# A change to a kernel

A Trainium2 kernel in raw Bass. Each change is traced through the code before it is run; then its result is given, and at the end why.

## The inputs

From the reference program:

~~~python
D_MODEL = 1024
BATCH = 1
SEQ = 512
DEPTH = 2
HEAD_DIM = 64
ROPE_THETA = 500000.0
ROPE_FRAC = 4
EPS = 1e-6
Q_BLOCK = 128
A_WIDTH = D_MODEL // 2
A_GROUPS = 4
A_GDIM = A_WIDTH // A_GROUPS
A_CHUNK = 128
B_HEADS = 8
B_QK_DIM = 32
B_V_DIM = 2 * B_QK_DIM
B_WIDTH = B_HEADS * B_V_DIM
C_WIDTH = D_MODEL // 2
C_KERNEL = 31
D_HEADS = 8
D_KV_GROUPS = 2
D_WIDTH = D_HEADS * HEAD_DIM
CMP_BLOCK = 32
CMP_STRIDE = 16
CMP_HIDDEN = 2 * HEAD_DIM
SLC_BLOCK = 64
SLC_TOPK = 16
WINDOW = 512
MEM_TOKENS = 256
M_HEADS = 4
M_WIDTH = M_HEADS * HEAD_DIM
MIX_WIDTH = A_WIDTH + B_WIDTH + M_WIDTH
EVEN_SPLITS = (A_WIDTH, A_WIDTH, A_WIDTH,
               2 * B_HEADS * B_QK_DIM, 2 * B_HEADS * B_QK_DIM, B_WIDTH, B_WIDTH,
               M_WIDTH, M_WIDTH)
ODD_SPLITS = (C_WIDTH, C_WIDTH, C_WIDTH,
              D_WIDTH, 6 * D_KV_GROUPS * HEAD_DIM, 3 * D_HEADS, D_WIDTH,
              M_WIDTH, M_WIDTH)
EVEN_IN = sum(EVEN_SPLITS)
ODD_IN = sum(ODD_SPLITS)
DEPTH_2 = 1
def setup_inputs(seed=0):
    out = dict(first_inputs(seed))
    for name, value in second_inputs(seed + 1).items():
        if name != "x":
            out[name + "_2"] = value
    return out
def setup_inputs(seed=0):
    import zlib
    import numpy as np
    out = dict(_drawn_inputs(seed))
    spreads = {}
    factors = {'mem_norm': 8.0,
     'l0_a_vnorm': 5.561,
     'l0_b_qnorm': 2.946,
     'l0_b_knorm': 2.867,
     'l0_b_lk1': 3.547,
     'l0_b_lq2': 8.0,
     'l0_b_subln': 3.591,
     'l0_m_qnorm': 8.0,
     'l0_m_knorm': 8.0,
     'l1_c_conv_b': 4.697,
     'l1_c_norm': 3.549,
     'l1_d_qnorm': 8.0,
     'l1_d_knorm': 8.0,
     'l1_d_cmp_pos_k': 8.0,
     'l1_d_cmp_pos_v': 8.0,
     'l1_m_qnorm': 8.0,
     'l1_m_knorm': 8.0,
     'ctx_2': 2.706,
     'ada_b_2': 2.668,
     'norm1_g_2': 5.609,
     'norm2_g_2': 3.759,
     'dn_norm_g_2': 7.281,
     'q_a_norm_g_2': 8.0,
     'kv_a_norm_g_2': 8.0,
     'q_norm_g_2': 8.0,
     'k_norm_g_2': 8.0}
    for name, (base, spread) in spreads.items():
        noise = np.random.default_rng([zlib.crc32(name.encode()), seed]).standard_normal(out[name].shape)
        drawn = base * np.exp(spread * noise) if base else spread * noise
        out[name] = jnp.asarray(drawn.astype(out[name].dtype))
    for name, factor in factors.items():
        out[name] = (out[name] * factor).astype(out[name].dtype)
    return out
~~~

## The kernel

This version passes the check below. Parts that the changes do not touch are left out, as marked.

~~~python
from contextlib import ExitStack
import math
import numpy as np
import concourse.bass as bass
from concourse import mybir
F32 = mybir.dt.float32
ALU = mybir.AluOpType
ACT = mybir.ActivationFunctionType
AX_X = mybir.AxisListType.X
P = 128
D = 1024
KD = D // P
SEQ = 512
TX = SEQ // P
MEM = 256
TM = MEM // P
EPS = 1e-6
SLOT = 4096
SLOTS = 3
# ... lines 20 to 23 left out
    def __init__(self, sem, base):
        self.sem = sem
        self.base = base
# ... lines 27 to 29 left out
    def __init__(self, sem):
        self.sem = sem
        self.count = 0
# ... lines 33 to 36 left out
class Kit:
    def __init__(self, nc, stack):
        self.nc = nc
        self.stack = stack
        self.sems = {}
        self.totals = {}
        self.ps = stack.enter_context(nc.psum_tensor("banks", [P, 8, 512], F32))
        self.dve_step = Steps(self.sem("dve_step"))
        self.act_step = Steps(self.sem("act_step"))
        self.pool_step = Steps(self.sem("pool_step"))
        self.n_names = 0
        self.place = {}
# ... lines 49 to 53 left out
    def counter(self, name, total):
        sem = self.sem(name)
        base = self.totals[name]
        self.totals[name] += total
        return Counter(sem, base)
    def place_constants(self, stack, name, place):
        width = max(at + n for at, n in place.values())
        const = self.sb(stack, name, [P, width])
        self.place |= {k: (const, at, n) for k, (at, n) in place.items()}
        return const
    def part(self, name, tiles=1):
        const, at, n = self.place[name]
        c = const[:, at:at + n]
        return c if tiles == 1 else c.rearrange("p (t n) -> p t n", t=tiles)
    def sb(self, stack, name, shape):
        self.n_names += 1
        return stack.enter_context(self.nc.sbuf_tensor(f"{name}_{self.n_names}", shape, F32))
class WeightStream:
    def __init__(self, kit, stack):
        self.ring = kit.sb(stack, "weight_ring", [P, SLOTS, SLOT])
        self.landed = [kit.sem(f"weights_landed_{s}") for s in range(SLOTS)]
        self.used = kit.sem("weights_used")
        self.plan = []
        self.goal = []
        self.issued = 0
    def _plan(self, nk, nn, parts):
        i = len(self.plan)
        before = self.goal[i - SLOTS] if i >= SLOTS else 0
# ... lines 82 to 84 left out
    def add(self, src, nk, nn):
        return self._plan(nk, nn, [(0, P, src.rearrange("(k p) n -> p k n", p=P))])
    def add_twice(self, src):
        nk = src.shape[0] // 64
        s = src.rearrange("(k p) n -> p k n", p=64)
        return self._plan(nk, src.shape[1], [(0, 64, s), (64, P, s)])
    def chunk(self, i):
        nk, nn, _ = self.plan[i]
        return self.ring[:, i % SLOTS, 0:nk * nn].rearrange("p (k n) -> p k n", k=nk)
    def load_ahead(self, sp, done, ahead=SLOTS):
        while self.issued < min(done + ahead, len(self.plan)):
            i = self.issued
            if i >= SLOTS:
                sp.wait_ge(self.used, i - SLOTS + 1)
            for p0, p1, src in self.plan[i][2]:
                sp.dma_start(self.chunk(i)[p0:p1], src).then_inc(self.landed[i % SLOTS], 16)
            self.issued += 1
    def arrived(self, pe, i):
        pe.wait_ge(self.landed[i % SLOTS], self.goal[i])
class ExpertStream:
    ROOM = 2 * 1408
    def __init__(self, kit, ring, early, a):
        self.kit = kit
# ... lines 108 to 112 left out
        for _ in self.rooms:
            self.count_room()
        self.used = kit.sem("expert_weights_used")
# ... lines 116 to 133 left out
    def chunk(self, i):
        nk, nn, _ = self.plan[i]
        return self.rooms[i % self.slots][:, 0:nk * nn].rearrange("p (k n) -> p k n", k=nk)
    def load_until(self, sp, end):
        for i in range(self.issued, end):
            if i >= self.slots:
                sp.wait_ge(self.used, i - self.slots + 1)
            sp.dma_start(self.chunk(i), self.plan[i][2].rearrange("(p k) n -> p k n", p=P)).then_inc(self.landed[i % self.slots], 16)
        self.issued = max(self.issued, end)
    def arrived(self, pe, i):
        pe.wait_ge(self.landed[i % self.slots], 16 * (i // self.slots + 1))
# ... lines 145 to 154 stand in the diff
            chunks = []
# ... lines 156 to 162 stand in the diff
    nc = kit.nc
    work = []
    for n0, nn, chunks in matrix.groups:
# ... lines 166 to 168 left out
    taken = [kit.counter("taken_dve", len(range(0, total, engines))), kit.counter("taken_act", len(range(1, total, 2)) if engines == 2 else 0)]
    flat = [u for _, us in work for u in us]
    with nc.Block() as block:
# ... lines 172 to 175 left out
        def _(pe):
            first = 0
# ... lines 178 to 199 left out
        def _(dve):
            for u in range(0, total, engines):
                m, cols, _, put = flat[u]
# ... lines 203 to 205 left out
        def _(act):
            for u in (range(1, total, 2) if engines == 2 else ()):
                m, cols, _, put = flat[u]
                act.wait_ge(products.sem, products(u + 1))
                put(act, True, kit.ps[0:m, u % 8, 0:cols]).then_inc(taken[1].sem, 1)
class Beside:
    def __init__(self, kit, stream, work, banks, follows=None):
        self.kit, self.stream, self.banks, self.follows = kit, stream, banks, follows
        self.groups, self.first, u = [], [], 0
        for matrix, units in work:
            self.first.append(u)
            for n0, nn, ((i, _, _),) in matrix.groups:
                us = units(n0, nn)
                self.groups.append((i, u, us, matrix.nk))
                u += len(us)
        self.first.append(u)
        self.flat = [x for _, _, us, _ in self.groups for x in us]
        self.total = u
        self.bank0 = follows.total if follows else 0
        self.last = self.groups[-1][0]
        self.products = kit.counter("products", u)
        self.taken = kit.counter("taken_dve" if follows else "taken_act", u)
    def wait_taken(self, eng, units):
        eng.wait_ge(self.taken.sem, self.taken(units))
    def bank(self, u):
        m, cols, _, _ = self.flat[u]
        return self.kit.ps[0:m, (self.bank0 + u) % self.banks, 0:cols]
    def tensor(self, pe, before=None, halves=None, behind=None):
        kit = self.kit
        for i, first, us, nk in self.groups:
# ... lines 236 to 256 left out
            pe.wait_ge(self.products.sem, self.products(first + len(us)))
            pe.sem_inc(self.stream.used, 1)
    def scalar(self, act, u):
        _, _, _, put = self.flat[u]
        act.wait_ge(self.products.sem, self.products(u + 1))
        put(act, self.bank(u)).then_inc(self.taken.sem, 1)
    def vector(self, dve, u):
# ... lines 264 to 269 stand in the diff
            return kit.nc.scalar.activation(dst, psum, ACT.Copy)
# ... lines 271 to 280 left out
def norm_and_turn(kit, src, tiles, dst, gain, shift=None, rows=None, sync=None, landed=None, roots=None):
    nc = kit.nc
    T = len(tiles)
    nk = src.shape[2] // P
    ng = nk // 4
    with ExitStack() as st:
        sq = kit.sb(st, "squares", [P, src.shape[2]])
        ss = kit.sb(st, "square_sums", [P, T]) if roots is None else roots
        xs = kit.sb(st, "scaled_rows", [P, 2, src.shape[2]]) if rows is None else rows
# ... lines 290 to 294 left out
        turned = kit.counter("turned", T * ng)
        taken = [kit.counter("taken_dve", T * (ng // 2)), kit.counter("taken_act", T * (ng // 2))]
        assert ng == 2
        def take(eng, act, i):
# ... lines 299 to 302 left out
            for q in range(4):
# ... lines 304 to 307 left out
                if act:
                    ins = nc.scalar.activation(out, ps, ACT.Identity, scale=gain[:, k:k + 1],
                                               bias=0.0 if shift is None else shift[:, k:k + 1])
# ... lines 311 to 355 left out
def turn(kit, groups):
    nc = kit.nc
    G = len(groups)
    turned = kit.counter("turned", G)
    taken = [kit.counter("taken_dve", (G + 1) // 2), kit.counter("taken_act", G // 2)]
# ... lines 361 to 397 left out
        turned = kit.counter("probs_turned", U)
        kept = [kit.counter("turned_kept_dve", (U + 1) // 2), kit.counter("turned_kept_act", U // 2)]
        summed = kit.counter("values_summed", U)
# ... lines 401 to 530 left out
def attend_twins(kit, units, groups, compressed=None, room=None, out_room=None):
    nc = kit.nc
    U, G = len(units), len(groups)
# ... lines 534 to 543 left out
        turned = kit.counter("probs_turned", U)
        kept = [kit.counter("turned_kept_dve", U), kit.counter("turned_kept_act", U)]
        summed = kit.counter("values_summed", U)
# ... lines 547 to 651 left out
        elementwise(kit, vector=vector, scalar=scalar, gpsimd=gpsimd, tensor=tensor)
# ... lines 653 to 668 left out
        turned = kit.counter("probs_turned", U)
# ... lines 670 to 673 left out
        kept = [kit.counter("turned_kept_dve", kept_until(0, U - 1)), kit.counter("turned_kept_act", kept_until(1, U - 1))]
        summed = kit.counter("values_summed", U)
# ... lines 676 to 785 left out
        elementwise(kit, vector=vector, scalar=scalar, gpsimd=gpsimd, tensor=tensor)
class CompressedBranch:
    def __init__(self, kit, st, qT, kcT, values, gates, out):
        self.kit, self.qT, self.kcT, self.values, self.gates, self.out = kit, qT, kcT, values, gates, out
        self.p = kit.sb(st, "compressed_probs", [P, TX, 2, 4, 32])
        self.pT = kit.sb(st, "compressed_probs_turned", [P, TX, 2, P])
        self.small = kit.sb(st, "compressed_small", [P, TX, 3, 8])
        self.scored = kit.counter("compressed_scored", TX)
        self.shifted = kit.counter("compressed_shifted", TX)
        self.exps = kit.counter("compressed_exps", TX)
        self.weighted = kit.counter("compressed_weighted", TX)
        self.turned = kit.counter("compressed_turned", TX)
        self.kept = kit.counter("compressed_kept", TX)
        self.summed = kit.counter("compressed_summed", TX)
        self.parked = kit.counter("compressed_parked", TX)
    def seen(self, t):
        return self.p[:, t, :, :, 0:N_CMP]
    def tensor(self, pe):
        kit, nc = self.kit, self.kit.nc
        for t in range(TX):
            for h in range(8):
                b = 64 * (h % 2)
                ins = nc.tensor.matmul(kit.ps[:, 2 * t + h % 2, 32 * (h // 2):32 * (h // 2) + N_CMP], self.qT[b:b + 64, h // 2, t * P:(t + 1) * P],
                                       self.kcT[b:b + 64, h // 4, :], start=True, stop=True)
            ins.then_inc(self.scored.sem, 1)
        for t in range(TX):
            pe.wait_ge(self.weighted.sem, self.weighted(t + 1))
            for par in range(2):
                ins = nc.tensor.transpose(kit.ps[:, 2 * t + par, 0:P], self.p[:, t, par, :, :].rearrange("p h n -> p (h n)"), kit.ident)
            ins.then_inc(self.turned.sem, 1)
        pe.wait_ge(self.kept.sem, self.kept(TX))
        for t in range(TX):
            by_parity = kit.ps[:, 4 + t, :].rearrange("p (h r d) -> p r h d", h=4, r=2)
            for par in range(2):
                ins = nc.tensor.matmul(by_parity[:, par], self.pT[:, t, par, :], self.values, start=(par == 0), stop=(par == 1))
            ins.then_inc(self.summed.sem, 1)
# ... lines 822 to 824 left out
        kit, nc = self.kit, self.kit.nc
        step = kit.dve_step
# ... lines 827 to 853 left out
        kit, nc = self.kit, self.kit.nc
# ... lines 855 to 865 left out
    at = 0
    for src, _, _ in parts:
        n, G, d = src.shape
# ... lines 869 to 873 left out
    return kit.nc.scalar.activation(ms, ms, ACT.Sqrt, bias=kit.eps[0:ms.shape[0], :])
def scale_rows(kit, dve, ms, parts):
    nc = kit.nc
    n, G = parts[0][0].shape[0], sum(src.shape[1] for src, _, _ in parts)
    kit.dve_step(dve, nc.vector.reciprocal(ms[0:n, 0:G], ms[0:n, 0:G]))
    at = 0
    for src, dst, _ in parts:
        n, G, d = src.shape
        ins = nc.vector.tensor_tensor(dst, src, ms[0:n, at:at + G].unsqueeze(2).broadcast_to([n, G, d]), ALU.mult)
# ... lines 883 to 885 left out
        n, G, d = src.shape
        g = gain if len(gain.shape) == 3 else gain.unsqueeze(1).broadcast_to([n, G, d])
        ins = nc.vector.tensor_tensor(dst, dst, g, ALU.mult)
# ... lines 889 to 891 left out
    step = kit.dve_step
# ... lines 893 to 942 left out
    for d, before in (("f", col < row), ("b", col > row)):
# ... lines 944 to 967 left out
    at, place = 0, {}
# ... lines 969 to 1005 left out
def memory_joined(mq_turned, mk_turned, mem_v, group0):
    units = []
    for t in range(TX):
        for f in range(2):
            maps = [(mq_turned[64 * r:64 * r + 64, f, t * P:(t + 1) * P], mk_turned[64 * r:64 * r + 64, f, :]) for r in range(2)]
# ... lines 1011 to 1021 stand in the diff
    m["cmp_k"] = stream.add_twice(a["l1_d_cmp_w1_k"])
    m["cmp_v"] = stream.add_twice(a["l1_d_cmp_w1_v"])
    m["in1_late"] = Matrix(stream, a["l1_w_in"], [(1024, 512), (2816, 24), (2840, 512)], KD)
    m["out1"] = Matrix(stream, a["l1_w_out"], columns(0, D), k_parts=[(4, 4), (8, 2), (0, 4)])
    return m
def elementwise(kit, vector=None, scalar=None, gpsimd=None, tensor=None, sync=None):
# ... lines 1028 to 1039 left out
    groups = []
# ... lines 1041 to 1043 left out
def project_mix(kit, stream, matrix, x, mix, mixT, early, roots, vector, scalar):
    nc = kit.nc
    NK = matrix.nk
    ks = early + [k for k in range(NK) if k not in early]
    NE = len(early)
    R = 6
    total = len(matrix.groups) * TX
    turned = kit.counter("turned", NK)
    kept = kit.counter("turned_kept_act", NK)
    late_ready = kit.counter("late_ready", 1)
    products = kit.counter("products", total)
    taken = kit.counter("taken_dve", total)
    sums = kit.counter("row_sums", TX)
    with ExitStack() as st:
# ... lines 1058 to 1060 left out
        def tensor(pe):
            def turn(i):
                if i >= 2:
                    pe.wait_ge(kept.sem, kept(i - 1))
                for t in range(TX):
                    ins = nc.tensor.transpose(bank(i)[:, t, :], mix[:, t, ks[i] * P:(ks[i] + 1) * P], kit.ident)
                ins.then_inc(turned.sem, 1)
# ... lines 1068 to 1095 left out
        def act_program(act):
            def keep(i):
                act.wait_ge(turned.sem, turned(i + 1))
                nc.scalar.activation(mixT[:, ks[i], :].rearrange("p (t n) -> p t n", t=TX), bank(i), ACT.Copy).then_inc(kept.sem, 1)
# ... lines 1100 to 1104 left out
            for t in range(TX):
                act.wait_ge(taken.sem, taken(total - TX + t + 1))
# ... lines 1107 to 1111 left out
        def dve_program(dve):
            vector(dve)
            dve.sem_inc(late_ready.sem, 1)
            for g, (n0, nn, _) in enumerate(matrix.groups):
                for t in range(TX):
                    u = TX * g + t
                    dve.wait_ge(products.sem, products(u + 1))
                    dst = x[:, t, n0:n0 + nn]
                    nc.vector.tensor_tensor(dst, dst, kit.ps[:, u % R, 0:nn], ALU.add).then_inc(taken.sem, 1)
# ... lines 1121 to 1127 stand in the diff
        mem = spare[:, 0, 0:TM * D].rearrange("p (t d) -> p t d", d=D)
# ... lines 1129 to 1163 stand in the diff
                for dst, src in ((cs[:, :, 0], a["c_2"][0]), (cs[:, :, 1], a["c_ctx_2"]), (ada_b[:, 0:24], a["ada_b_2"][0, 0:3 * D])):
                    sp.dma_start(dst, as_columns(src)).then_inc(c_landed.sem, 16)
                sp.dma_start(ada_b[:, 24:40].rearrange("p (i j) -> p i j", j=2), as_pairs(a["ada_b_2"][0, 3 * D:5 * D])).then_inc(c_landed.sem, 16)
                sp.dma_start(mem[:, :, :], a["mem"][0].rearrange("(t p) d -> p t d", p=P)).then_inc(mem_landed.sem, 16)
                sp.dma_start(x[:, :, :], a["x"][0].rearrange("(t p) d -> p t d", p=P)).then_inc(x_landed.sem, 16)
                sp.dma_start(const[:, :], a["constants"]).then_inc(const_landed.sem, 16)
                for dst, src in ((g_mem, a["mem_norm"]), (g_in, a["l0_norm"])):
# ... lines 1171 to 1184 stand in the diff
            g = 2 * i + (1 if act else 0)
            eng.wait_ge(turned.sem, turned(g + 1))
            for q in range(4):
                k = 4 * (g % 2) + q
                ps, out = kit.ps[:, g % 4, q * P:(q + 1) * P], dst[:, k, t * P:(t + 1) * P]
                if act:
                    ins = nc.scalar.activation(out, ps, ACT.Identity, scale=gain[:, k:k + 1], bias=0.0)
                else:
                    ins = nc.vector.tensor_scalar(out, ps, gain[:, k:k + 1], None, ALU.mult)
# ... lines 1194 to 1200 stand in the diff
                else:
                    act.wait_ge(sums.sem, sums(i))
                if i == TM:
                    act.wait_ge(x_landed.sem, x_landed(16))
                nc.scalar.activation(sq[:, :], rows[i][0], ACT.Square, scale=D ** -0.5, accum_out=ss[:, i:i + 1]).then_inc(sums.sem, 1)
                if i == TM - 1:
                    act.wait_ge(const_landed.sem, const_landed(48))
                    act.wait_ge(sums.sem, sums(TM))
                    root(kit, ss[:, 0:TM]).then_inc(rooted.sem, 1)
            act.wait_ge(sums.sem, sums(R))
# ... lines 1211 to 1223 stand in the diff
                if i >= 3:
                    dve.wait_ge(turned.sem, turned(2 * (i - 2)))
                nc.vector.tensor_scalar(xs[:, i % 3, :], rows[i][0], ss[:, i:i + 1], None, ALU.mult).then_inc(scaled.sem, 1)
            for i in range(R):
                if i in (0, TM):
                    end = TM if i == 0 else R
                    dve.wait_ge(rooted.sem, rooted(1 + (i > 0)))
                    step(dve, nc.vector.reciprocal(ss[:, i:end], ss[:, i:end]))
                scale(i)
# ... lines 1233 to 1242 stand in the diff
                for h in range(2):
                    g = 2 * i + h
                    if g >= 4:
                        pe.wait_ge(taken[g % 2].sem, taken[g % 2]((g - 4) // 2 + 1))
                    for q in range(4):
# ... lines 1248 to 1288 stand in the diff
    step = kit.dve_step
    with ExitStack() as st:
        sb = lambda name, shape: kit.sb(st, name, shape)
        y = sb("projected", [P, TX, 4096])
        mem_kv = sb("memory_kv", [P, TM, 512])
        g_in = sb("gain_in", [P, KD])
# ... lines 1295 to 1303 left out
        pairs = [(vn[:, :], row_bc(a["l0_a_vnorm"])),
# ... lines 1305 to 1310 left out
        U, V, AG, BQ, BK, BV, BG, MQ, MG = 0, 512, 1024, 1536, 2048, 2560, 3072, 3584, 3840
# ... lines 1312 to 1314 left out
        mqT = kit.sb(ts, "mem_queries_turned", [P, 2, SEQ])
# ... lines 1316 to 1322 stand in the diff
            sq = kit.sb(hs, "squares", [P, 1024])
            ms = kit.sb(hs, "mean_squares", [P, TX * 36 + TM * 4 + TX * 4])
# ... lines 1325 to 1330 left out
            summed = kit.counter("turned_kept_dve", 4)
# ... lines 1332 to 1343 left out
            def rows_units(n0, nn):
                def unit(t):
                    def put(act, psum):
                        dst = y[:, t, n0:n0 + nn]
                        if n0 == MQ:
                            nc.scalar.activation(dst[:, 0:256], psum[:, 0:256], ACT.Copy)
                            return nc.scalar.activation(dst[:, 256:512], psum[:, 256:512], ACT.Silu)
                        return nc.scalar.activation(dst, psum, func.get(n0, ACT.Copy))
                    return P, nn, lambda w, j, k: (hT[:, k, t * P:(t + 1) * P], w[:, j, :]), put
                return [unit(t) for t in range(TX)]
# ... lines 1354 to 1361 stand in the diff
                    turns.append(([y[:, t, n0 + f * P:n0 + (f + 1) * P] for t in range(TX)], dst[:, f, :].rearrange("p (t n) -> p t n", t=TX)))
            for f in range(2):
                turns.append(([mem_kv[:, t, f * P:(f + 1) * P] for t in range(TM)], mkT[:, f, :].rearrange("p (t n) -> p t n", t=TM)))
# ... lines 1365 to 1368 left out
            def turn_bank(i):
                srcs = turns[i][0]
                p, w = srcs[0].shape
# ... lines 1372 to 1378 stand in the diff
                        if i >= 2:
                            pe.wait_ge(turns_taken.sem, turns_taken(i - 1))
                        for n, src in enumerate(srcs):
                            ins = nc.tensor.transpose(turn_bank(i)[:, n, :], src, kit.ident[0:src.shape[0], 0:src.shape[0]])
                        ins.then_inc(turned.sem, 1)
                def mix(pe):
                    pe.wait_ge(masked.sem, masked(1))
                    for g in range(4):
                        if g >= 2:
# ... lines 1388 to 1399 stand in the diff
                    if u == first[AG]:
                        act.wait_ge(sums.sem, sums(2))
                        root(kit, ms[:, n_first:]).then_inc(roots.sem, 1)
                    flow.scalar(act, u)
            def vector(dve):
# ... lines 1405 to 1408 left out
                nc.vector.tensor_reduce(lam[:, 0:2], lq[:, 0:2, :], AX_X, ALU.add).then_inc(lam_ready.sem, 1)
# ... lines 1410 to 1412 left out
                flow.wait_taken(dve, first[MQ] + TX)
                mean_squares(kit, dve, sq, ms[:, 0:n_first], parts)
                dve.sem_inc(sums.sem, 1)
                flow.wait_taken(dve, first[V] + TX)
                dve.wait_ge(roots.sem, roots(1))
                mean_squares(kit, dve, sq, ms[:, n_first:], v_parts)
                dve.sem_inc(sums.sem, 1)
# ... lines 1420 to 1423 left out
                dve.sem_inc(rows_ready.sem, 1)
                dve.wait_ge(roots.sem, roots(2))
                scale_rows(kit, dve, ms[:, n_first:], v_parts)
                for i in range(len(turns)):
# ... lines 1428 to 1433 stand in the diff
                    dve.wait_ge(mixed.sem, mixed(g + 1))
                    u = y[:, :, U + g * P:U + (g + 1) * P]
                    ins = nc.vector.scalar_tensor_tensor(u, kit.ps[:, 6 + g % 2, :].rearrange("p (t d) -> p t d", t=TX), bsT[:, g:g + 1], u, ALU.add, ALU.mult)
                    ins.then_inc(summed.sem, 1)
                    dve.wait_ge(summed.sem, summed(g + 1))
# ... lines 1439 to 1475 left out
def second_rows(kit, st, stream, m, hT, memT, at):
    nc = kit.nc
    step = kit.dve_step
    tb, conv_a, conv_y, raw, mem_kv, yc, vc, cw, cwT, cb, posT, w2, dqk, mqk, PAD = (
        at[n] for n in ("tb", "conv_a", "conv_y", "raw", "mem_kv", "yc", "vc", "cw", "cwT", "cb", "posT", "w2", "dqk", "mqk", "PAD"))
    DQ, KV, BGT, DG, MQ, MG = (at[n] for n in ("DQ", "KV", "BGT", "DG", "MQ", "MG"))
# ... lines 1482 to 1511 left out
    def mem_units(n0, nn):
        return [(P, nn, lambda w, j, k, t=t: (memT[:, k, t * P:(t + 1) * P], w[:, j, :]),
                 lambda act, psum, t=t: nc.scalar.activation(mem_kv[:, t, n0:n0 + nn], psum, ACT.Copy)) for t in range(TM)]
    def units(n0, nn):
# ... lines 1516 to 1522 left out
        def rows(t):
# ... lines 1524 to 1531 left out
    flow = Beside(kit, stream, [(m["mem1"], mem_units), (m["in1"], units), (m["in1_late"], units)], 6)
# ... lines 1533 to 1537 left out
    last = gates_in + TX
    turns = []
    for dst, n0, nf in ((at["qT"], DQ, 4), (at["mqT"], MQ, 2)):
# ... lines 1541 to 1550 left out
    turned = kit.counter("turned", len(turns))
# ... lines 1552 to 1665 left out
    elementwise(kit, vector=vector, scalar=scalar, tensor=tensor, sync=sync)
def second_layer(kit, stream, m, a, x, memT, row_roots):
    nc = kit.nc
    step = kit.dve_step
    with ExitStack() as st:
        sb = lambda name, shape: kit.sb(st, name, shape)
# ... lines 1672 to 1677 left out
        g_in = sb("gain_in", [P, KD])
# ... lines 1679 to 1691 left out
        pairs = [(g_in[:, :], as_columns(a["l1_norm"])), (cw[:, :], a["l1_c_conv_w"]), (cb[:, :], as_columns(a["l1_c_conv_b"])),
                 (cn[:, :], row_bc(a["l1_c_norm"])), (dqk[:, 0, :], row_bc(a["l1_d_qnorm"])), (dqk[:, 1, :], row_bc(a["l1_d_knorm"])),
                 (mqk[:, 0, :], row_bc(a["l1_m_qnorm"])), (mqk[:, 1, :], row_bc(a["l1_m_knorm"]))] + pos_pairs
        CG, DQ, KV, BGT, DG, MQ, MG = 0, 512, 1024, 1536, 1560, 2072, 2328
# ... lines 1696 to 1766 left out
CTX = 256
TC = CTX // P
# ... lines 1769 to 1794 left out
    parked = kit.counter("parked", 16 * len(pairs))
# ... lines 1796 to 1801 left out
def second_block(kit, stream, m, a, x, out, place, place3, cols, rows_park, row_roots):
    nc = kit.nc
    step = kit.dve_step
    with ExitStack() as st:
        sb = lambda name, shape: kit.sb(st, name, shape)
        const = kit.place_constants(st, "constants2", place)
        x_park = nc.dram_tensor("x_park", (P, TX, D), F32).ap()
        h_park = nc.dram_tensor("h_park", (P, KD, SEQ), F32).ap()
        s_park = nc.dram_tensor("small_park", (P, TA, N_SMALL), F32).ap()
        y_park = nc.dram_tensor("y_park", (P, TX, D), F32).ap()
# ... lines 1812 to 1835 left out
def second_opening(kit, a, x, const, hT, cwT, gx, g12, cols, scratch, parks, row_roots):
    nc = kit.nc
    step = kit.dve_step
    R = TX + TC
    NT = 3 * HEADS
# ... lines 1841 to 1843 left out
    xs = flat[:, (TC + 1) * D:(TC + 4) * D].rearrange("p (i d) -> p i d", d=D)
    cw = flat[0:5, (TC + 4) * D:(TC + 4) * D + DN_QKV]
    x_park, h_park = parks
    parked = kit.counter("parked", 32)
# ... lines 1848 to 1850 left out
        rows = [(x[:, t, :], CTX + t * P, gx[:, 0, :], cols[:, 0:8, 0]) for t in range(TX)]
# ... lines 1852 to 1858 left out
        turned = kit.counter("turned", 2 * R + NT // 4)
        taken = [kit.counter("taken_dve", R + NT // 8), kit.counter("taken_act", R + NT // 8)]
# ... lines 1861 to 1944 left out
        elementwise(kit, vector=vector, scalar=scalar, tensor=tensor, sync=sync)
# ... lines 1946 to 1948 left out
    step = kit.dve_step
# ... lines 1950 to 1963 left out
        taken = kit.counter("taken_act", 2 * NT + n_small // 2)
# ... lines 1965 to 1989 left out
                    ins = nc.tensor.matmul(kit.ps[:, RING + b, 0:L // 2], kit.part("ones"), sq[:, c % 2, b * (L // 2):(b + 1) * (L // 2)], start=True, stop=True)
# ... lines 1991 to 2085 left out
        elementwise(kit, vector=vector, scalar=scalar, tensor=tensor, sync=sync)
def delta_net(kit, a, qk, v_tok, ab, scratch, o):
    nc = kit.nc
    step = kit.dve_step
    H = HEADS
    with ExitStack() as st:
        sb = lambda name, shape: kit.sb(st, name, shape)
# ... lines 2093 to 2106 left out
        summed = kit.counter("cum_summed", 1)
# ... lines 2108 to 2138 left out
        def tensor(pe):
            pe.wait_ge(asked.sem, asked(2))
            for r, d in enumerate("fb"):
                nc.tensor.matmul(kit.ps[:, 0, r * TA * H:(r + 1) * TA * H], kit.part("tri_" + d), g[:, r, :, :].rearrange("p t h -> p (t h)"), start=True, stop=True)
            for b, name in ((1, "same"), (2, "half0"), (3, "half1")):
                ins = nc.tensor.matmul(kit.ps[:, b, 0:W], kit.part(name), flat(g), start=True, stop=True)
            ins.then_inc(summed.sem, 1)
        elementwise(kit, vector=vector, scalar=scalar, tensor=tensor)
# ... lines 2147 to 2397 left out
        elementwise(kit, tensor=in_turn(0), gpsimd=in_turn(1), scalar=in_turn(2), vector=in_turn(3))
# ... lines 2399 to 2490 left out
            def turn(j):
                if j >= 2:
                    i = j - 2
                    pe.wait_ge(kept[job_side(i)].sem, kept[job_side(i)](kept_jobs(i)))
                for n, src in enumerate(job(j)[0]):
                    ins = nc.tensor.transpose(bank(j)[:, n, :], src, kit.ident)
                ins.then_inc(turned.sem, 1)
# ... lines 2498 to 2541 left out
        def keep(eng, side, j):
            eng.wait_ge(turned.sem, turned(j + 1))
            if side:
                nc.scalar.activation(job(j)[1], bank(j), ACT.Copy).then_inc(kept[1].sem, 1)
            else:
                nc.vector.tensor_copy(job(j)[1], bank(j)).then_inc(kept[0].sem, 1)
# ... lines 2548 to 2698 left out
            def tensor(pe):
                def turn_latents(pe):
                    pe.wait_ge(c_ready.sem, c_ready(1))
                    for i, (srcs, _) in enumerate(turns):
                        if i >= 2:
                            pe.wait_ge(c_taken.sem, c_taken(i - 1))
                        for n, src in enumerate(srcs):
                            ins = nc.tensor.transpose(turn_bank(i)[:, n, :], src, kit.ident)
                        ins.then_inc(turned.sem, 1)
                    pe.wait_ge(c_taken.sem, c_taken(len(turns)))
                pe.wait_ge(turned_rows.sem, turned_rows(16))
                flow.tensor(pe, {first_q: turn_latents})
# ... lines 2711 to 2998 left out
            def tensor(pe):
                pe.wait_ge(aff_ready.sem, aff_ready(1))
                for t in range(TX):
                    ins = nc.tensor.transpose(kit.ps[0:E, 1, t * P:(t + 1) * P], aff[:, t, :], kit.ident)
                ins.then_inc(aff_turned.sem, 1)
                pe.wait_ge(chosen.sem, chosen(1))
                for t in range(TX):
                    ins = nc.tensor.transpose(kit.ps[:, 2, t * E:(t + 1) * E], work[:, t * P:(t + 1) * P], kit.ident[0:E, 0:E])
                ins.then_inc(chosen_turned.sem, 1)
                pe.wait_ge(chosen_rows.sem, chosen_rows(1))
                for t in range(TX):
                    for s in range(t + 1):
                        ins = nc.tensor.matmul(kit.ps[:, 3, t * E:(t + 1) * E], kit.part("upper" if s == t else "ones"), sel[:, s, :], start=(s == 0), stop=(s == t))
                ins.then_inc(counted.sem, 1)
# ... lines 3013 to 3244 left out
~~~

## The check

Each version is built for the chip and then run in the instruction-level simulator with its race detector on. The run must end, and the outputs must be finite and agree with the reference within bounds. A version can fail by a data race, a semaphore race, a deadlock, NaN or inf, wrong values, a read of memory that it has not written, or a refusal by the build. The simulator fills memory that was never written with NaN and refuses most reads of bytes that still belong to an earlier tile.

## Change 1, to the kernel above

~~~diff
--- before.py
+++ after.py
@@ -145,10 +145,11 @@
         return self.chunk(i)
 class Matrix:
     def __init__(self, stream, w, col_groups, k_step=None, k_parts=None):
-        rows = w.shape[0]
-        nk = rows // P
-        self.nk = nk
+        self.nk = w.shape[0] // P
         self.groups = []
+        self.extend(stream, w, col_groups, k_step, k_parts)
+    def extend(self, stream, w, col_groups, k_step=None, k_parts=None):
+        nk = self.nk
         if k_parts is None:
             k_parts = columns(0, nk, k_step)
         for n0, nn in col_groups:
@@ -156,7 +157,8 @@
             for k0, kk in k_parts:
                 chunks.append((stream.add(w[k0 * P:(k0 + kk) * P, n0:n0 + nn], kk, nn), k0, kk))
             self.groups.append((n0, nn, chunks))
-        self.last = self.groups[-1][2][-1][0]
+        if self.groups:
+            self.last = self.groups[-1][2][-1][0]
 def columns(n0, n1, step=512):
     return [(a, min(step, n1 - a)) for a in range(n0, n1, step)]
 def project(kit, stream, matrix, units, engines=2, ahead=SLOTS):
@@ -264,6 +266,68 @@
         _, _, _, put = self.flat[u]
         dve.wait_ge(self.products.sem, self.products(u + 1))
         put(dve, self.bank(u)).then_inc(self.taken.sem, 1)
+class Modulation:
+    def __init__(self, kit, stream, matrix, silu_c, bias, quarters, gate_rows):
+        self.kit, self.stream, self.groups = kit, stream, matrix.groups
+        self.silu_c, self.bias, self.quarters, self.gate_rows = silu_c, bias, quarters, gate_rows
+        G = len(self.groups)
+        self.gates = [g for g, (n0, _, _) in enumerate(self.groups) if n0 // D in (2, 5)]
+        self.last_columns = max(g for g in range(G) if g not in self.gates)
+        self.summed = kit.counter("ada_summed", G)
+        self.kept = kit.counter("ada_kept", G)
+        self.turned = kit.counter("ada_turned", 1)
+        self.row_summed = kit.counter("gate_row_summed", len(self.gates))
+        self.row_kept = kit.counter("gate_row_kept", len(self.gates))
+        self.c_ready = kit.counter("silu_c_ready", 1)
+        self.bias_landed = kit.counter("gate_bias_landed", 32)
+    def product(self, pe, g):
+        kit = self.kit
+        ((i, _, _),) = self.groups[g][2]
+        self.stream.arrived(pe, i)
+        w = self.stream.chunk(i)
+        if g == 0:
+            pe.wait_ge(self.c_ready.sem, self.c_ready(1))
+        if g >= 2:
+            pe.wait_ge(self.kept.sem, self.kept(g - 1))
+        for k in range(KD):
+            r = 32 * (k % 4)
+            ins = kit.nc.tensor.matmul(kit.ps[r:r + 32, 6 + g % 2, :], self.silu_c[:, k, :], w[:, k, :], start=(k < 4), stop=(k >= 4), tile_position=(0, r))
+        ins.then_inc(self.summed.sem, 1)
+    def used(self, pe, g):
+        pe.wait_ge(self.summed.sem, self.summed(g + 1))
+        pe.sem_inc(self.stream.used, 1)
+    def turn(self, pe, g):
+        kit, nc = self.kit, self.kit.nc
+        n0 = self.groups[g][0]
+        pe.wait_ge(self.kept.sem, self.kept(g + 1))
+        if g in self.gates:
+            i = self.gates.index(g)
+            pe.wait_ge(self.bias_landed.sem, self.bias_landed(32))
+            if i:
+                pe.wait_ge(self.row_kept.sem, self.row_kept(i))
+            nc.tensor.matmul(kit.ps[0:2, 5, :], kit.part("sum_quarters"), self.quarters[:, g % 2, :], start=True, stop=False)
+            nc.tensor.matmul(kit.ps[0:2, 5, :], kit.part("ones")[0:1, 0:2], self.gate_rows[:, i, :], start=False, stop=True).then_inc(self.row_summed.sem, 1)
+            return
+        for f in range(4):
+            c = n0 // P + f
+            at = slice(f * P, (f + 1) * P) if c < 24 else slice(f // 2 * 2 * P + f % 2, (f // 2 + 1) * 2 * P, 2)
+            ins = nc.tensor.matmul(kit.ps[:, 4, 256 + 2 * c:258 + 2 * c], self.quarters[:, g % 2, at], kit.part("sum_quarters"), start=True, stop=True)
+        if g == self.last_columns:
+            ins.then_inc(self.turned.sem, 1)
+    def keep(self, act, g):
+        act.wait_ge(self.summed.sem, self.summed(g + 1))
+        self.kit.nc.scalar.activation(self.quarters[:, g % 2, :], self.kit.ps[:, 6 + g % 2, :], ACT.Copy).then_inc(self.kept.sem, 1)
+    def keep_row(self, act, g):
+        if g in self.gates:
+            i = self.gates.index(g)
+            act.wait_ge(self.row_summed.sem, self.row_summed(i + 1))
+            self.kit.nc.scalar.activation(self.gate_rows[:, i, :], self.kit.ps[0:1, 5, :], ACT.Copy).then_inc(self.row_kept.sem, 1)
+    def columns(self, dve, cols):
+        kit = self.kit
+        dve.wait_ge(self.turned.sem, self.turned(1))
+        for c0 in (0, 24):
+            kit.dve_step(dve, kit.nc.vector.tensor_tensor(cols[:, c0:c0 + 16, :], kit.ps[:, 4, 256 + 2 * c0:288 + 2 * c0].rearrange("p (c i) -> p c i", c=16),
+                                                          self.bias[:, c0:c0 + 16].unsqueeze(2).broadcast_to([P, 16, 2]), ALU.add))
 def put_copy(kit, dst):
     def put(eng, act, psum):
         if act:
@@ -1011,11 +1075,16 @@
             values = [[mem_v[:, m, 256 + h * 64:256 + (h + 1) * 64] for m in range(TM)] for h in (2 * f, 2 * f + 1)]
             units.append(dict(maps=maps, n=MEM, causal=False, merged=False, values=values, at=(128 * f, 128 * f + 64), group=group0 + t, factor=None))
     return units
+ADA_BEFORE = ((1, 2), (3, 4), (5, 6), (7, 8), (9, 10), (11,), (), ())
 def load_matrices_first(stream, a):
     m = {}
-    m["ada"] = Matrix(stream, a["ada_w_2"][0], columns(0, 6 * D), KD)
+    ada, rows = a["ada_w_2"][0], a["l0_w_in"]
+    m["ada"] = Matrix(stream, ada, [(0, 512)], KD)
     m["mem0"] = Matrix(stream, a["l0_m_wkv"], columns(0, 512), KD)
-    m["in0"] = Matrix(stream, a["l0_w_in"], [(n0, 512) for n0 in (1536, 2048, 3584, 512, 0, 1024, 3072, 2560)], KD)
+    m["in0"] = Matrix(stream, rows, [], KD)
+    for i, n0 in enumerate((1536, 2048, 3584, 512, 0, 1024, 3072, 2560)):
+        m["ada"].extend(stream, ada, [(512 * g, 512) for g in ADA_BEFORE[i]], KD)
+        m["in0"].extend(stream, rows, [(n0, 512)], KD)
     m["out0"] = Matrix(stream, a["l0_w_out"], columns(0, D), k_parts=[(0, 4), (8, 2), (4, 4)])
     m["mem1"] = Matrix(stream, a["l1_m_wkv"], columns(0, 512), KD)
     m["in1"] = Matrix(stream, a["l1_w_in"], [(0, 512), (512, 512), (2048, 256), (1536, 512), (2304, 512), (3352, 512)], KD)
@@ -1121,7 +1190,7 @@
         def sync(sp):
             stream.load_ahead(sp, matrix.last + 1)
         elementwise(kit, vector=dve_program, scalar=act_program, tensor=tensor, sync=sync)
-def opening(kit, stream, m, a, const, x, memT, hT, g_in, pairs, cols, rows_park, spare):
+def opening(kit, stream, a, const, x, memT, hT, g_in, pairs, modulation, spare):
     nc = kit.nc
     step = kit.dve_step
     with ExitStack() as es:
@@ -1129,35 +1198,21 @@
         g_mem = kit.sb(es, "memory_gain", [P, KD])
         sq = spare[:, 1, 0:D]
         ss = kit.sb(es, "square_sums", [P, TM + TX])
-        xs = spare[:, 1, D:4 * D].rearrange("p (i d) -> p i d", d=D)
-        cs = kit.sb(es, "silu_c", [P, KD, 32])
-        ada_b = kit.sb(es, "ada_bias", [P, 48])
-        quarters = kit.sb(es, "ada_quarters", [P, 2, 512])
-        gate_rows = kit.sb(es, "gate_rows", [1, 2 * D])
+        xs = spare[:, 1:4, D:2 * D]
+        cs, ada_b = modulation.silu_c, modulation.bias
         rows = [(mem[:, t, :], memT, t, g_mem) for t in range(TM)] + [(x[:, t, :], hT, t, g_in) for t in range(TX)]
         R = len(rows)
-        groups = m["ada"].groups
-        G = len(groups)
-        gate_groups = [g for g, (n0, _, _) in enumerate(groups) if n0 // D in (2, 5)]
         cleared = kit.counter("c_cleared", 1)
         c_landed = kit.counter("c_landed", 64)
         const_landed = kit.counter("const_landed", 48)
         mem_landed = kit.counter("gain_landed", 16)
         x_landed = kit.counter("rows_landed", 16)
         loaded = kit.counter("loaded", 16 * len(pairs))
-        bias_landed = kit.counter("gate_bias_landed", 32)
-        parked = kit.counter("parked", 32)
-        c_ready = kit.counter("silu_c_ready", 1)
         sums = kit.counter("row_sums", R)
         rooted = kit.counter("roots_ready", 2)
         scaled = kit.counter("rows_scaled", R)
         turned = kit.counter("turned", 2 * R)
         taken = [kit.counter("taken_dve", R), kit.counter("taken_act", R)]
-        ada_summed = kit.counter("ada_summed", G)
-        ada_kept = kit.counter("ada_kept", G)
-        ada_turned = kit.counter("ada_turned", 1)
-        row_summed = kit.counter("gate_row_summed", 4)
-        row_kept = kit.counter("gate_row_kept", 4)
         def sync(sp):
             sp.wait_ge(cleared.sem, cleared(1))
             with nc.allow_non_contiguous_dma("columns of small vectors"):
@@ -1171,14 +1226,10 @@
                     sp.dma_start(dst[:, :], as_columns(src)).then_inc(const_landed.sem, 16)
                 stream.load_ahead(sp, 0)
                 for i, c0 in enumerate((2 * D, 5 * D)):
-                    sp.dma_start(gate_rows[0:1, i * D:(i + 1) * D], a["ada_b_2"][0:1, c0:c0 + D]).then_inc(bias_landed.sem, 16)
+                    sp.dma_start(modulation.gate_rows[:, 2 * i:2 * i + 2, :], a["ada_b_2"][0:1, c0:c0 + D].rearrange("o (i n) -> o i n", i=2)).then_inc(modulation.bias_landed.sem, 16)
                 for dst, src in pairs:
                     sp.dma_start(dst, src).then_inc(loaded.sem, 16)
-            stream.load_ahead(sp, m["ada"].last + 1)
-            sp.wait_ge(row_kept.sem, row_kept(4))
-            for i in range(2):
-                sp.dma_start(rows_park[0:1, i * D:(i + 1) * D], gate_rows[0:1, i * D:(i + 1) * D]).then_inc(parked.sem, 16)
-            sp.wait_ge(parked.sem, parked(32))
+            stream.load_ahead(sp, 1)
             sp.wait_ge(loaded.sem, loaded(16 * len(pairs)))
         def take(eng, act, i):
             _, dst, t, gain = rows[i]
@@ -1194,7 +1245,7 @@
             ins.then_inc(taken[g % 2].sem, 1)
         def scalar(act):
             act.wait_ge(c_landed.sem, c_landed(64))
-            nc.scalar.activation(cs[:, :, :], cs[:, :, :], ACT.Silu).then_inc(c_ready.sem, 1)
+            nc.scalar.activation(cs[:, :, :], cs[:, :, :], ACT.Silu).then_inc(modulation.c_ready.sem, 1)
             for i in range(R):
                 if i == 0:
                     act.wait_ge(mem_landed.sem, mem_landed(16))
@@ -1211,13 +1262,7 @@
             root(kit, ss[:, TM:R]).then_inc(rooted.sem, 1)
             for i in range(R):
                 take(act, True, i)
-            for g in range(G):
-                act.wait_ge(ada_summed.sem, ada_summed(g + 1))
-                nc.scalar.activation(quarters[:, g % 2, :], kit.ps[:, 6 + g % 2, :], ACT.Copy).then_inc(ada_kept.sem, 1)
-                if g in gate_groups:
-                    i = gate_groups.index(g)
-                    act.wait_ge(row_summed.sem, row_summed(i + 1))
-                    nc.scalar.activation(gate_rows[0:1, i * 512:(i + 1) * 512], kit.ps[0:1, i, :], ACT.Copy).then_inc(row_kept.sem, 1)
+            modulation.keep(act, 0)
         def vector(dve):
             nc.vector.memset(cs[:, :, :], 0.0).then_inc(cleared.sem, 1)
             def scale(i):
@@ -1233,10 +1278,6 @@
                 if i:
                     take(dve, False, i - 1)
             take(dve, False, R - 1)
-            dve.wait_ge(ada_turned.sem, ada_turned(1))
-            for c0 in (0, 24):
-                step(dve, nc.vector.tensor_tensor(cols[:, c0:c0 + 16, :], kit.ps[:, 4, 256 + 2 * c0:288 + 2 * c0].rearrange("p (c i) -> p c i", c=16),
-                                                  ada_b[:, c0:c0 + 16].unsqueeze(2).broadcast_to([P, 16, 2]), ALU.add))
         def tensor(pe):
             def turn_rows(i):
                 pe.wait_ge(scaled.sem, scaled(i + 1))
@@ -1248,41 +1289,13 @@
                         k = 4 * h + q
                         ins = nc.tensor.transpose(kit.ps[:, g % 4, q * P:(q + 1) * P], xs[:, i % 3, k * P:(k + 1) * P], kit.ident[:, :])
                     ins.then_inc(turned.sem, 1)
-            def turn_sums(g):
-                n0 = groups[g][0]
-                pe.wait_ge(ada_kept.sem, ada_kept(g + 1))
-                if g in gate_groups:
-                    i = gate_groups.index(g)
-                    pe.wait_ge(bias_landed.sem, bias_landed(32))
-                    nc.tensor.matmul(kit.ps[0:2, i, :], kit.part("sum_quarters"), quarters[:, g % 2, :], start=True, stop=False)
-                    nc.tensor.matmul(kit.ps[0:2, i, :], kit.part("ones")[0:1, 0:2], gate_rows[0:1, i * 512:(i + 1) * 512], start=False, stop=True).then_inc(row_summed.sem, 1)
-                    return
-                for f in range(4):
-                    c = n0 // P + f
-                    at = slice(f * P, (f + 1) * P) if c < 24 else slice(f // 2 * 2 * P + f % 2, (f // 2 + 1) * 2 * P, 2)
-                    ins = nc.tensor.matmul(kit.ps[:, 4, 256 + 2 * c:258 + 2 * c], quarters[:, g % 2, at], kit.part("sum_quarters"), start=True, stop=True)
-                if g == G - 3:
-                    ins.then_inc(ada_turned.sem, 1)
             pe.wait_ge(const_landed.sem, const_landed(48))
             for i in range(R):
                 turn_rows(i)
-            pe.wait_ge(c_ready.sem, c_ready(1))
-            for side in range(2):
-                pe.wait_ge(taken[side].sem, taken[side](R))
-            for g, (n0, nn, ((i, _, _),)) in enumerate(groups):
-                stream.arrived(pe, i)
-                w = stream.chunk(i)
-                if g >= 2:
-                    pe.wait_ge(ada_kept.sem, ada_kept(g - 1))
-                for k in range(KD):
-                    r = 32 * (k % 4)
-                    ins = nc.tensor.matmul(kit.ps[r:r + 32, 6 + g % 2, :], cs[:, k, :], w[:, k, :], start=(k < 4), stop=(k >= 4), tile_position=(0, r))
-                ins.then_inc(ada_summed.sem, 1)
-                if g:
-                    turn_sums(g - 1)
-                pe.wait_ge(ada_summed.sem, ada_summed(g + 1))
-                pe.sem_inc(stream.used, 1)
-            turn_sums(G - 1)
+                if i == R - 2:
+                    modulation.product(pe, 0)
+                    modulation.used(pe, 0)
+            modulation.turn(pe, 0)
         elementwise(kit, vector=vector, scalar=scalar, tensor=tensor, sync=sync)
 def first_layer(kit, stream, m, a, const, x, memT, cols, rows_park, row_roots):
     nc = kit.nc
@@ -1316,7 +1329,10 @@
         mkT = kit.sb(ts, "mem_keys_turned", [P, 2, MEM])
         with ExitStack() as hs:
             hT = kit.sb(hs, "rows_turned", [P, KD, SEQ])
-            opening(kit, stream, m, a, const, x, memT, hT, g_in, pairs, cols, rows_park, y)
+            silu_c = kit.sb(hs, "silu_c", [P, KD, 32])
+            ada_b = kit.sb(hs, "ada_bias", [P, 48])
+            modulation = Modulation(kit, stream, m["ada"], silu_c, ada_b, y[:, 0:2, BG:BG + 512], y[0:1, :, BV:BV + 512])
+            opening(kit, stream, a, const, x, memT, hT, g_in, pairs, modulation, y)
             wsT = kit.sb(hs, "spatial_turned", [P, 4, P])
             bsT = kit.sb(hs, "spatial_bias_turned", [P, 4])
             vnorm = kit.sb(hs, "v_normed", [P, TX, 512])
@@ -1354,8 +1370,10 @@
             def mem_units(n0, nn):
                 return [(P, nn, lambda w, j, k, t=t: (memT[:, k, t * P:(t + 1) * P], w[:, j, :]),
                          lambda act, psum, t=t: nc.scalar.activation(mem_kv[:, t, n0:n0 + nn], psum, ACT.Copy)) for t in range(TM)]
-            flow = Beside(kit, stream, [(m["mem0"], mem_units), (m["in0"], rows_units)], 6)
+            flow = Beside(kit, stream, [(m["mem0"], mem_units), (m["in0"], rows_units)], 4)
             first = {n0: TM + TX * i for i, (n0, _, _) in enumerate(m["in0"].groups)}
+            modulated = {TM + TX * i: gs for i, gs in enumerate(ADA_BEFORE) if gs}
+            parked = kit.counter("parked", 32)
             turns = []
             for dst, n0, nf in ((qT, BQ, 4), (kT, BK, 4), (mqT, MQ, 2)):
                 for f in range(nf):
@@ -1372,7 +1390,19 @@
                 return kit.ps[0:w, 6 + i % 2, 0:len(srcs) * p].rearrange("w (n p) -> w n p", p=p)
             def sync(sp):
                 stream.load_ahead(sp, flow.last + 1, 0)
+                sp.wait_ge(modulation.row_kept.sem, modulation.row_kept(4))
+                for i in range(2):
+                    sp.dma_start(rows_park[0:1, i * D:(i + 1) * D].rearrange("o (i n) -> o i n", i=2), modulation.gate_rows[:, 2 * i:2 * i + 2, :]).then_inc(parked.sem, 16)
+                sp.wait_ge(parked.sem, parked(32))
             def tensor(pe):
+                def modulate(gs):
+                    def go(pe):
+                        for g in gs:
+                            modulation.product(pe, g)
+                        for g in gs:
+                            modulation.used(pe, g)
+                            modulation.turn(pe, g)
+                    return go
                 def turn_rows(pe):
                     pe.wait_ge(rows_ready.sem, rows_ready(1))
                     for i, (srcs, _) in enumerate(turns):
@@ -1388,12 +1418,18 @@
                             pe.wait_ge(summed.sem, summed(g - 1))
                         nc.tensor.matmul(kit.ps[:, 6 + g % 2, :].rearrange("p (t d) -> p t d", t=TX), wsT[:, g, :], vnorm[:, :, g * P:(g + 1) * P],
                                          start=True, stop=True).then_inc(mixed.sem, 1)
-                flow.tensor(pe, {first[BG]: turn_rows, first[BV]: mix})
+                flow.tensor(pe, {first[BG]: turn_rows, first[BV]: mix} | {u: modulate(gs) for u, gs in modulated.items()})
             masked = kit.counter("spatial_masked", 1)
             def scalar(act):
                 act.wait_ge(lam_ready.sem, lam_ready(1))
                 nc.scalar.activation(lam[:, 2:4], lam[:, 0:2], ACT.Exp).then_inc(lam_exp.sem, 1)
                 for u in range(flow.total):
+                    for g in modulated.get(u, ()):
+                        modulation.keep(act, g)
+                    for g in modulated.get(u, ()):
+                        modulation.keep_row(act, g)
+                    if u == first[BV]:
+                        act.wait_ge(parked.sem, parked(32))
                     if u == first[V] + 3:
                         act.wait_ge(sums.sem, sums(1))
                         root(kit, ms[:, 0:n_first]).then_inc(roots.sem, 1)
@@ -1428,6 +1464,7 @@
                     dve.wait_ge(turned.sem, turned(i + 1))
                     nc.vector.tensor_copy(turns[i][1], turn_bank(i)).then_inc(turns_taken.sem, 1)
                 dve.wait_ge(turns_taken.sem, turns_taken(len(turns)))
+                modulation.columns(dve, cols)
                 nc.vector.tensor_tensor(wsT[:, :, :], wsT[:, :, :], kit.part("upper").unsqueeze(1).broadcast_to([P, 4, P]), ALU.mult).then_inc(masked.sem, 1)
                 flow.wait_taken(dve, first[AG] + TX)
                 for g in range(4):
~~~

### Trace

1. The diff in order.
 - `Matrix` gains `extend`; `last` is set only when groups exist.
 - `Modulation` is new: PSUM banks 4, 5, 6, 7 and semaphores `ada_*`, `gate_row_*`, `silu_c_ready`, `gate_bias_landed`.
 - `ADA_BEFORE` interleaves the ada chunks with the `in0` chunks.
 - `opening`: `xs` moves to `spare[:, 1:4, D:2 * D]`; only ada group 0 stays, placed after `turn_rows(R - 2)`; PE waits on `taken`, the park DMAs and the column add leave.
 - `first_layer`: `silu_c` and `ada_b` live in `hs`; `quarters` and `gate_rows` are slices of `y`; the flow uses 4 banks; hooks are added on PE, ACT, DVE and SP.

2. Chunk numbering. ada0=0, mem0=1, ada1=2, ada2=3, BQ=4, ada3=5, ada4=6, BK=7, ada5=8, ada6=9, MQ=10, ada7=11, ada8=12, V=13, ada9=14, ada10=15, U=16, ada11=17, AG=18, BG=19, BV=20. `Matrix(..., [], KD)` builds no group, and each `extend` sets `last`. `columns(0, 8, 8)` gives one k part, so the unpack `((i, _, _),)` holds. `in0` keeps eight groups in the old order, so `first` is right: BQ=2, BK=6, V=14, AG=22, BG=26, BV=30.

3. Does the ring starve or deadlock? `opening` issues 0, 1, 2. Then `load_ahead(sp, 1)` issues chunk 3 after `used >= 1`, which `modulation.used(pe, 0)` supplies. In the flow, chunk i waits for `used >= i - 2`. PE before BQ needs chunks 2 and 3; chunk 3 was issued already. Before BK, product(3) needs chunk 5 (`used >= 3`) and product(4) chunk 6 (`used >= 4`); `used` is 5 after BQ. The deciding lines for where the hook sits against `arrived` are left out, but even if BK's arrival came first, chunk 7 needs `used >= 5`, already true. Last: chunk 20 needs 18, supplied once ada11 is used. PE consumes in chunk order, so the counts name the right chunks.

4. PE against ACT around modulation. At u=2 PE runs product(1), product(2) (waits kept 1, from the opening), used(1), turn(1) (kept 2), used(2), turn(2) (kept 3). ACT finishes units 0 and 1, then keep(1) waits summed 2 and keep(2) summed 3. No cycle. At u=6 product(4) waits kept 3, met by keep(2); turn(4) waits kept 5, the bias, then row_summed goes to 1; ACT does keep(3), keep(4), keep_row(4). For (5, 6), turn(5) waits row_kept 1, already posted, and ACT's keep(6) needs product(6), which waits only kept 5. For (9, 10): turn(10) is gate i=2 and waits row_kept 2, from keep_row(5). For (11,): row_kept 3 is from keep_row(10). All close.

5. Are the two `quarters` slots overwritten while PE reads them? keep(3) writes slot 1 after summed 4, posted by product(3), which PE issues after turn(1). The Trainium skill says matmuls start and complete in program order, so summed 4 implies that turn(1)'s reads are done. The same holds for keep(10) over turn(8) and keep(11) over turn(9). Within (9, 10), the two keeps use slots 1 and 0. Safe.

6. Products' banks. Product(g) writes bank `6 + g % 2` after kept(g-1), meaning keep(g-2) has read it. Product(1) takes bank 7, first used there. `turn_rows` writes banks 6 and 7 before BG; by then PE has waited kept 12 in turn(11), so both readers are finished.

7. Banks 4 and 5. The flow now stays in 0..3 through `(self.bank0 + u) % self.banks`. Columns c use bank 4 offset 256+2c, up to 256+78+2=336. Non-gate groups are 0-3 and 6-9; they give c=0..15 and 24..39, exactly what `columns` reads. `last_columns` is 9, and its turn posts `ada_turned`. Groups 10 and 11 write bank 5 only, so DVE's read of bank 4 meets no PE write. Bank 5 gets `start=True` again only after the previous row is kept. The Trainium skill describes that flag as clearing bits over the bank and quadrant; no other group is open in bank 5.

8. Aliases in `y` during the opening. `mem` is tile 0, columns 0..2047; `sq` tile 1, 0..1023; `xs` tiles 1..3, 1024..2047; `quarters` tiles 0..1, 3072..3583; `gate_rows` partition 0, 2560..3071 of four tiles. All disjoint. `xs[:, i % 3, :]` still has shape [P, 1024].

9. Aliases during the flow. BQ writes 1536..2047, BK 2048..2559, MQ 3584..4095, V, U and AG below 1536: none touches 2560..3583. BG at u=26 overwrites `quarters`; ACT has passed keep_row(11), which waited row_summed 4, the last read of either slot. BV at u=30 overwrites `gate_rows`; is the park DMA finished? `act.wait_ge(parked.sem, parked(32))` demands both full increments. SP issues those DMAs after row_kept 4 and after chunk 20, whose issue needs only `used >= 18`; ACT's wait at BV blocks neither.

10. Gate values. The bias DMA puts `2*i:2*i+2` rows of 512, matching gates 4, 5, 10, 11 at indices 0..3. The one-row matmul has lhsT [1, 2] and rhs [1, 512]. PE waits bias_landed 32 before any read; keep_row then replaces the row after row_summed. The park writes the same 1024 columns per half.

11. Removed waits. PE no longer waits `taken[side](R)` in the opening. Product 0 uses bank 6 and turn(0) bank 4, neither among the take banks 0..3. The flow's first writes to banks 0..3 and reads of `hT` come in the next `elementwise` call. The old code already let DVE read bank 4 last in the opening with no PE wait before the next call wrote bank 4 at u=4, so an end-of-block ordering is shown by that passing access. `ada_b` reaches DVE through c_landed, c_ready, PE and `ada_turned`.

12. DVE and semaphores. `modulation.columns` sits after the turns; PE posted `ada_turned` before U, so it cannot stall. `masked` follows and mix waits for it. ACT at AG waits sums(2), which asks only for V's taken units and roots(1). `parked` is now created after the opening and before later `parked` counters, so bases stay ordered.

13. Space. `hs` grows by 1024 + 192 bytes while the opening loses `quarters` and `gate_rows`, 12 KiB. The total cannot be formed from the printed lines.

14. Weighing. No fault was found. The riskiest new access is ACT's BV write over `gate_rows`, closed by `act.wait_ge(parked.sem, parked(32))`; next is the BG write over `quarters`, closed by keep_row(11). Residual doubt lies in the omitted hook lines and the small space growth. The forecast is a pass.

Verdict before the run: it passes the check (chance of passing: 88 in 100).

### Result

The version passed the check. It also gave the right result on a Trainium2 chip.

## Why change 1 passed

A near version failed with a data race:

~~~text
RaceCondition: Single-core race (core 0)
WRITE(projected_7) without proper synchronization with prior op WRITE(projected_7) that updates gate_bias_landed to 16, but this WRITE only waited on gate_bias_landed >= 0. The prior op is SDMA packets on HWDGE queue of SP (qSPDynamicHW) engines 0,1 (#12 on engine 0).
Prior Instruction I-249 :  SP DMACopy out=[dt.float32@projected_7_set+2560:[[16384, 1], [4096, 2], [1, 512]]] in=[dt.float32@in_ada_b_2_set+2048:[[512, 2], [1, 1], [1, 512]]] queue=qSPDynamicHW mode=Copy oob_is_err=True cce_op=AluOpType.bypass single_packet=False ant_dge_precooked=False  update:S[gate_bias_landed]+=16
[cut]
~~~

From that version to this one:

~~~diff
--- before.py
+++ after.py
@@ -1199,5 +1199,5 @@
         sq = spare[:, 1, 0:D]
         ss = kit.sb(es, "square_sums", [P, TM + TX])
-        xs = spare[:, 1, D:4 * D].rearrange("p (i d) -> p i d", d=D)
+        xs = spare[:, 1:4, D:2 * D]
         cs, ada_b = modulation.silu_c, modulation.bias
         rows = [(mem[:, t, :], memT, t, g_mem) for t in range(TM)] + [(x[:, t, :], hT, t, g_in) for t in range(TX)]
~~~

The tight place is `y`, which during `opening` serves as `mem`, `sq`, `xs`, `quarters` and `gate_rows` at once. `gate_rows` is `y[0:1, :, BV:BV + 512]`, columns 2560..3071 of all four tiles on partition 0, filled by two DMAs. `xs = spare[:, 1:4, D:2 * D]` keeps the three scaled rows in columns 1024..2047 of tiles 1 to 3, clear of `sq` (tile 1, 0..1023), `mem` (tile 0, 0..2047), `gate_rows` and `quarters` (tiles 0 and 1, 3072..3583).

The near version had `spare[:, 1, D:4 * D]`, tile 1, columns 1024..4095. Its slot 1 is columns 2048..3071, covering the bias row of tile 1. The message's prior DMA writes `projected_7_set+2560` with `[4096, 2], [1, 512]`, so tiles 0 and 1, and raises `gate_bias_landed`. The later write waited only for `gate_bias_landed >= 0`. Its instruction is cut; it is likely the DVE's `tensor_scalar` into `xs[:, i % 3, :]`, which has no wait on that semaphore.

The rule, from the message, is that an engine's compute write to bytes that a DMA on SP's queue writes first needs a wait that shows that DMA complete; the new slice removes the shared bytes instead. Before the change, `gate_rows` was an own tensor, so the old `xs` slice was safe.

The trace in hindsight. Step 8 decided it: it lists all five aliases of `y` with their column ranges and finds them disjoint, the very property whose loss gives the near version's race. The last step names the BV write over `gate_rows` as the riskiest access instead, but step 8 had closed the real one. Step 11 rests on the left-out body of `elementwise` for the order between calls, and step 3 on the left-out hook position in `Beside.tensor`. The pass settles both in the simulator, and that the space left open in step 13 fits; the chip run gave the right result.

To carry over. When a buffer of its own becomes a slice of a shared scratch tensor, list the tile and column range of every live view of that tensor, including unchanged ones, and check each slot against each DMA destination.
